# Expert-weight loads regrouped to one expert and 256 rows per tile, with matching contraction slices in the MoE stage

A Trainium2 kernel in Tile, reviewed for correctness before it was run.

## The reference

~~~python
import math
import jax, jax.numpy as jnp
from jax import lax
import numpy as np
D_MODEL = 1024
BATCH = 1
SEQ = 256
DEPTH = 1
HG_HEADS = 4
HG_DK = 128
HG_DV = 128
HG_KEY_WIDTH = HG_HEADS * HG_DK
HG_WIDTH = HG_HEADS * HG_DV
HG_CHUNK = 64
MB_HEADS = 8
MB_DH = 64
MB_WIDTH = MB_HEADS * MB_DH
MB_BLOCK = 256
MB_TOPK = 3
MB_QCHUNK = 16
REL_BUCKETS = 32
REL_MAX_DIST = 128
N_GROUPS = 4
EXPERTS_PER_GROUP = 8
N_EXPERTS = N_GROUPS * EXPERTS_PER_GROUP
TOP_K = 2
EXPERT_HIDDEN = 512
MOE_BLOCK = 128
DN_ALPHA = (2.0 * DEPTH) ** 0.25
DN_BETA = (8.0 * DEPTH) ** -0.25
NORM_EPS = 1e-5
IN_SIZES = (HG_KEY_WIDTH, HG_KEY_WIDTH, HG_WIDTH, HG_WIDTH, MB_WIDTH, MB_WIDTH, MB_WIDTH, D_MODEL, D_MODEL)
IN_COLS = sum(IN_SIZES)
kernel_name = 'hybrid_hgrn2_moba_hmoe_block'
def layer_norm(x, g, b):
    xf = x.astype(jnp.float32)
    mu = jnp.mean(xf, axis=-1, keepdims=True)
    xc = xf - mu
    var = jnp.mean(xc * xc, axis=-1, keepdims=True)
    return (xc * lax.rsqrt(var + NORM_EPS) * g.astype(jnp.float32) + b.astype(jnp.float32)).astype(x.dtype)
def hgrn2_mixer(q, f_logit, i, g, lb, norm_g):
    B, S, _ = q.shape
    nc = S // HG_CHUNK
    f32 = jnp.float32
    lb = lb.astype(f32)
    z = f_logit.astype(f32)
    log_f = jnp.log(lb + (1.0 - lb) * jax.nn.sigmoid(z))
    k = (1.0 - lb) * jax.nn.sigmoid(-z)
    qf = jax.nn.silu(q.astype(f32))
    vf = i.astype(f32)
    def to_chunks(t, dh):
        return t.reshape(B, nc, HG_CHUNK, HG_HEADS, dh).transpose(1, 0, 3, 2, 4)
    causal = jnp.tril(jnp.ones((HG_CHUNK, HG_CHUNK), dtype=bool))
    def chunk_step(state, inp):
        qc, kc, vc, lfc = inp
        b = jnp.cumsum(lfc, axis=2)
        o_inter = jnp.einsum('bhtk,bhkv->bhtv', qc * jnp.exp(b), state)
        rel = b[:, :, :, None, :] - b[:, :, None, :, :]
        decay = jnp.exp(jnp.where(causal[:, :, None], rel, -jnp.inf))
        scores = jnp.einsum('bhtk,bhtsk,bhsk->bhts', qc, decay, kc)
        o_intra = jnp.einsum('bhts,bhsv->bhtv', scores, vc)
        b_end = b[:, :, -1:, :]
        state = (jnp.exp(b_end[:, :, 0, :])[..., None] * state
                 + jnp.einsum('bhsk,bhsv->bhkv', kc * jnp.exp(b_end - b), vc))
        return state, o_inter + o_intra
    s0 = jnp.zeros((B, HG_HEADS, HG_DK, HG_DV), f32)
    _, o = lax.scan(chunk_step, s0, (to_chunks(qf, HG_DK), to_chunks(k, HG_DK),
                                     to_chunks(vf, HG_DV), to_chunks(log_f, HG_DK)))
    o = o.transpose(1, 0, 3, 2, 4).reshape(B, S, HG_HEADS, HG_DV)
    o = o * lax.rsqrt(jnp.mean(o * o, axis=-1, keepdims=True) + NORM_EPS)
    o = o.reshape(B, S, HG_WIDTH) * norm_g.astype(f32) * jax.nn.silu(g.astype(f32))
    return o.astype(q.dtype)
def t5_bucket(dist):
    max_exact = REL_BUCKETS // 2
    d = jnp.maximum(dist, 1).astype(jnp.float32)
    log_part = max_exact + (jnp.log(d / max_exact) / math.log(REL_MAX_DIST / max_exact)
                            * (REL_BUCKETS - max_exact)).astype(jnp.int32)
    return jnp.where(dist < max_exact, dist, jnp.minimum(log_part, REL_BUCKETS - 1))
def moba_mixer(q, k, v, rel_bias):
    B, S, _ = q.shape
    f32 = jnp.float32
    nb = -(-S // MB_BLOCK)
    s_pad = nb * MB_BLOCK
    k_sel = min(MB_TOPK, nb)
    scale = MB_DH ** -0.5
    def to_heads(t):
        t = jnp.pad(t, ((0, 0), (0, s_pad - S), (0, 0)))
        return t.reshape(B, s_pad, MB_HEADS, MB_DH).transpose(0, 2, 1, 3)
    qh, kh, vh = to_heads(q), to_heads(k), to_heads(v)
    kb = kh.reshape(B, MB_HEADS, nb, MB_BLOCK, MB_DH)
    vb = vh.reshape(B, MB_HEADS, nb, MB_BLOCK, MB_DH)
    k_mean = jnp.mean(kb, axis=3)
    gate = jnp.einsum('bhsd,bhnd->bhsn', qh, k_mean).astype(f32)
    pos = jnp.arange(s_pad)
    fully_past = jnp.arange(nb)[None, :] < (pos // MB_BLOCK)[:, None]
    gate = jnp.where(fully_past, gate, -jnp.inf)
    top_val, top_idx = lax.top_k(gate, k_sel)
    top_ok = jnp.isfinite(top_val)
    rb = rel_bias.astype(f32).T
    b_ix = jnp.arange(B)[:, None, None, None]
    h_ix = jnp.arange(MB_HEADS)[None, :, None, None]
    def attend(c):
        t0 = c * MB_QCHUNK
        tq = t0 + jnp.arange(MB_QCHUNK)
        qc = lax.dynamic_slice_in_dim(qh, t0, MB_QCHUNK, axis=2)
        idx = lax.dynamic_slice_in_dim(top_idx, t0, MB_QCHUNK, axis=2)
        ok = lax.dynamic_slice_in_dim(top_ok, t0, MB_QCHUNK, axis=2)
        kg = kb[b_ix, h_ix, idx]
        vg = vb[b_ix, h_ix, idx]
        kpos = idx[..., None] * MB_BLOCK + jnp.arange(MB_BLOCK)
        bucket = t5_bucket(tq[None, None, :, None, None] - kpos)
        s_past = (jnp.einsum('bhqd,bhqjkd->bhqjk', qc, kg).astype(f32) * scale
                  + rb[h_ix[..., None], bucket])
        s_past = jnp.where(ok[..., None], s_past, -jnp.inf).reshape(B, MB_HEADS, MB_QCHUNK, k_sel * MB_BLOCK)
        j0 = (t0 // MB_BLOCK) * MB_BLOCK
        k_own = lax.dynamic_slice_in_dim(kh, j0, MB_BLOCK, axis=2)
        v_own = lax.dynamic_slice_in_dim(vh, j0, MB_BLOCK, axis=2)
        dist_own = tq[:, None] - (j0 + jnp.arange(MB_BLOCK))[None, :]
        s_own = (jnp.einsum('bhqd,bhkd->bhqk', qc, k_own).astype(f32) * scale
                 + rb[:, t5_bucket(jnp.maximum(dist_own, 0))])
        s_own = jnp.where(dist_own >= 0, s_own, -jnp.inf)
        p = jax.nn.softmax(jnp.concatenate([s_past, s_own], axis=-1), axis=-1)
        p_past = p[..., :k_sel * MB_BLOCK].reshape(B, MB_HEADS, MB_QCHUNK, k_sel, MB_BLOCK).astype(vg.dtype)
        p_own = p[..., k_sel * MB_BLOCK:].astype(v_own.dtype)
        return (jnp.einsum('bhqjk,bhqjkd->bhqd', p_past, vg)
                + jnp.einsum('bhqk,bhkd->bhqd', p_own, v_own))
    o = lax.map(attend, jnp.arange(s_pad // MB_QCHUNK))
    o = o.transpose(1, 0, 3, 2, 4).reshape(B, s_pad, MB_WIDTH)[:, :S]
    return o
def hier_moe(x, w_group, b_group, w_expert, b_expert, w_gate_up, w_down):
    B, S, D = x.shape
    n_tok = B * S
    n_asg = n_tok * TOP_K
    f32 = jnp.float32
    xt = x.reshape(n_tok, D)
    g_logits = (xt @ w_group + b_group).astype(f32)
    grp = jnp.argmax(g_logits, axis=-1)
    p_grp = jnp.take_along_axis(jax.nn.softmax(g_logits, axis=-1), grp[:, None], axis=1)
    e_logits = (xt @ w_expert + b_expert).astype(f32).reshape(n_tok, N_GROUPS, EXPERTS_PER_GROUP)
    e_in_grp = jnp.take_along_axis(e_logits, grp[:, None, None], axis=1)[:, 0]
    top_v, top_i = lax.top_k(e_in_grp, TOP_K)
    weights = (jax.nn.softmax(top_v, axis=-1) * p_grp).reshape(n_asg)
    expert = (grp[:, None] * EXPERTS_PER_GROUP + top_i).reshape(n_asg)
    token = jnp.repeat(jnp.arange(n_tok), TOP_K)
    order = jnp.argsort(expert)
    e_s, tok_s, w_s = expert[order], token[order], weights[order]
    counts = jax.ops.segment_sum(jnp.ones((n_asg,), jnp.int32), expert, num_segments=N_EXPERTS)
    starts = jnp.cumsum(counts) - counts
    padded = (counts + MOE_BLOCK - 1) // MOE_BLOCK * MOE_BLOCK
    pad_end = jnp.cumsum(padded)
    pad_start = pad_end - padded
    dest = pad_start[e_s] + jnp.arange(n_asg) - starts[e_s]
    n_blk = -(-n_asg // MOE_BLOCK) + N_EXPERTS
    n_rows = n_blk * MOE_BLOCK
    x_buf = jnp.zeros((n_rows, D), x.dtype).at[dest].set(xt[tok_s])
    blk_expert = jnp.minimum(jnp.searchsorted(pad_end, jnp.arange(n_blk) * MOE_BLOCK, side='right'),
                             N_EXPERTS - 1)
    def expert_block(args):
        xb, e = args
        gate, up = jnp.split(xb @ w_gate_up[e], 2, axis=-1)
        return (jax.nn.silu(gate) * up) @ w_down[e]
    y_buf = lax.map(expert_block, (x_buf.reshape(n_blk, MOE_BLOCK, D), blk_expert)).reshape(n_rows, D)
    y = jnp.zeros((n_tok, D), x.dtype).at[tok_s].add(y_buf[dest] * w_s[:, None].astype(x.dtype))
    return y.reshape(B, S, D)
def setup_inputs(seed: int = 0) -> dict:
    key = jax.random.key(seed)
    ks = jax.random.split(key, 20)
    f32 = jnp.float32
    L = DEPTH
    def normal(k, shape, std):
        return jax.random.normal(k, shape, f32) * std
    col_scale = jnp.concatenate([jnp.full((n,), s, f32) for n, s in
                                 zip(IN_SIZES, (1.0, 1.0, DN_BETA, 1.0, 1.0, 1.0, DN_BETA, 1.0, 1.0))])
    return {
        'x': normal(ks[0], (BATCH, SEQ, D_MODEL), 1.0),
        'w_in': normal(ks[1], (L, D_MODEL, IN_COLS), D_MODEL ** -0.5) * col_scale,
        'b_in': normal(ks[2], (L, IN_COLS), 0.02),
        'lb_logits': normal(ks[3], (L + 1, HG_KEY_WIDTH), 0.5),
        'hg_norm_g': 1.0 + normal(ks[4], (L, HG_WIDTH), 0.1),
        'rel_bias': normal(ks[5], (REL_BUCKETS, MB_HEADS), 0.5),
        'w_proj_a': normal(ks[6], (L, HG_WIDTH, D_MODEL), DN_BETA * HG_WIDTH ** -0.5),
        'w_proj_b': normal(ks[7], (L, MB_WIDTH, D_MODEL), DN_BETA * MB_WIDTH ** -0.5),
        'w_out': normal(ks[8], (L, D_MODEL, D_MODEL), DN_BETA * D_MODEL ** -0.5),
        'ln1_g': 1.0 + normal(ks[9], (L, D_MODEL), 0.1),
        'ln1_b': normal(ks[10], (L, D_MODEL), 0.02),
        'w_group': normal(ks[11], (L, D_MODEL, N_GROUPS), D_MODEL ** -0.5),
        'b_group': normal(ks[12], (L, N_GROUPS), 0.01),
        'w_expert': normal(ks[13], (L, D_MODEL, N_EXPERTS), D_MODEL ** -0.5),
        'b_expert': normal(ks[14], (L, N_EXPERTS), 0.01),
        'w_gate_up': normal(ks[15], (L, N_EXPERTS, D_MODEL, 2 * EXPERT_HIDDEN), D_MODEL ** -0.5),
        'w_down': normal(ks[16], (L, N_EXPERTS, EXPERT_HIDDEN, D_MODEL), DN_BETA * EXPERT_HIDDEN ** -0.5),
        'ln2_g': 1.0 + normal(ks[17], (L, D_MODEL), 0.1),
        'ln2_b': normal(ks[18], (L, D_MODEL), 0.02),
    }
def reference(x, w_in, b_in, lb_logits, hg_norm_g, rel_bias, w_proj_a, w_proj_b, w_out, ln1_g, ln1_b,
              w_group, b_group, w_expert, b_expert, w_gate_up, w_down, ln2_g, ln2_b):
    split_at = [int(s) for s in np.cumsum(IN_SIZES)[:-1]]
    lower_bounds = jnp.cumsum(jax.nn.softmax(lb_logits.astype(jnp.float32), axis=0), axis=0)
    for l in range(DEPTH):
        h = x
        proj = h @ w_in[l] + b_in[l]
        hg_q, hg_f, hg_i, hg_g, mb_q, mb_k, mb_v, gate_a, gate_b = jnp.split(proj, split_at, axis=-1)
        y_a = hgrn2_mixer(hg_q, hg_f, hg_i, hg_g, lower_bounds[l], hg_norm_g[l]) @ w_proj_a[l]
        y_b = moba_mixer(mb_q, mb_k, mb_v, rel_bias) @ w_proj_b[l]
        mixed = (jax.nn.sigmoid(gate_a) * y_a + jax.nn.sigmoid(gate_b) * y_b) @ w_out[l]
        x = layer_norm(DN_ALPHA * h + mixed, ln1_g[l], ln1_b[l])
        ffn = hier_moe(x, w_group[l], b_group[l], w_expert[l], b_expert[l], w_gate_up[l], w_down[l])
        x = layer_norm(DN_ALPHA * x + ffn, ln2_g[l], ln2_b[l])
    return x
_drawn_inputs = setup_inputs
def setup_inputs(seed=0):
    import zlib
    import numpy as np
    out = dict(_drawn_inputs(seed))
    spreads = {}
    factors = {'b_in': 4.448,
     'lb_logits': 6.653,
     'hg_norm_g': 3.82,
     'rel_bias': 4.593,
     'b_group': 15.424,
     'b_expert': 22.48,
     'ln2_b': 2.925}
    for name, (base, spread) in spreads.items():
        noise = np.random.default_rng([zlib.crc32(name.encode()), seed]).standard_normal(out[name].shape)
        drawn = base * np.exp(spread * noise) if base else spread * noise
        out[name] = __import__('jax').numpy.asarray(drawn.astype(out[name].dtype))
    for name, factor in factors.items():
        out[name] = (out[name] * factor).astype(out[name].dtype)
    return out
~~~

## The kernel before

This version passed the check below.

Parts that the change does not touch are left out, as marked.

~~~python
import math
from contextlib import ExitStack
import numpy as np
import concourse.bass as bass
import concourse.tile as tile
from concourse import mybir
from concourse.masks import make_identity
from concourse._compat import with_exitstack
F32 = mybir.dt.float32
F32R = mybir.dt.float32r
I32 = mybir.dt.int32
U32 = mybir.dt.uint32
AF = mybir.ActivationFunctionType
ALU = mybir.AluOpType
AX = mybir.AxisListType
PSUM = bass.MemoryType.PSUM
P = 128
S = 256
D = 1024
KD = D // P
NT = S // P
HG = 4
MH = 8
DH = 64
NG = 4
EPG = 8
NE = 32
HID = 512
CAP = 32
NQ = NE // 4
EPS = 1e-5
ALPHA = 2.0 ** 0.25
NEG = -1.0e30
C_Q, C_F, C_I, C_G = 0, 512, 1024, 1536
C_MQ, C_MK, C_MV = 2048, 2560, 3072
C_GA, C_GB = 3584, 4608
NEXP = 24
N_SPL = 3
N_ACC = 15
E_SPL = 8
E_PART = 10
E_NEXT = 25
OVER_Q = 4
N_WARM = (6, 1, 1, 5, 0, 14, 4)
W_PL = (0, 1, 2, 3)
XHI, XLO, XS = 4, 5, 6
# ... lines 47 to 49 left out
E_PL = (19, 20, 21, 22, 23, 24, XS, H3, H4, M1, M2, M3, M4, XHI, XLO, OH, M5, 2, G1, 3, H2, 0, 1, G2)
@with_exitstack
def kernel_body(ctx: ExitStack, tc: tile.TileContext, x, w_in, b_in, rows_in, relb, w_proj_a, w_proj_b,
                             w_out, w_router, b_router, w_gate_up, w_down, out):
    nc = tc.nc
    x2, o2 = x[0], out[0]
    const = ctx.enter_context(tc.tile_pool(name="const", bufs=1))
    big = ctx.enter_context(tc.tile_pool(name="big", bufs=1))
    ps2 = ctx.enter_context(tc.tile_pool(name="ps2", bufs=2, space=PSUM))
    ps1 = ctx.enter_context(tc.tile_pool(name="ps1", bufs=4, space=PSUM))
    dram = ctx.enter_context(tc.tile_pool(name="dram", bufs=1, space=bass.MemoryType.DRAM))
    def place(i, name):
        t = big.tile([P, 2048], F32, tag=f"s{i}", name=name)
        return t[:, 0:1024], t[:, 1024:2048], t
    def part(i, name, dt=F32):
        return big.tile([P, 1024], dt, tag=f"m{i}", name=name)
    def big1(name):
        return ps1.tile([P, 512], F32, tag="ps1", name=name)
    def big2(name):
        return ps2.tile([P, 2, 512], F32, tag="ps2", name=name)
# ... lines 70 to 73 left out
    w_srcs = []
    for w, c0, n in ([(w_in[0], c, 2) for c in (C_Q, C_F, C_I, C_MQ, C_MK, C_MV, C_G, C_GA, C_GB)]
                     + [(w_proj_a[0], 0, 1), (w_proj_b[0], 0, 1)]
                     + [(w_in[0], c + 512, 2) for c in (C_GA, C_GB)]
                     + [(w_proj_a[0], 512, 1), (w_proj_b[0], 512, 1)]):
        w_srcs += [w[a * 512:(a + 1) * 512, c0:c0 + 512].rearrange("(a p) c -> p a c", p=P) for a in range(n)]
    w_srcs += [w_out[0, a * 512:(a + 1) * 512, c0:c0 + 512].rearrange("(a p) c -> p a c", p=P)
               for a in range(2) for c0 in (0, 512)]
    w_tiles = []
    def w_load(cuts=((0, 4),)):
        i = len(w_tiles)
        if i < len(w_srcs):
            t = place(W_PL[i % 4], "w_t")[2].rearrange("p (a c) -> p a c", a=4)
            w_tiles.append(t)
            for a, b in cuts:
                yield nc.sync.dma_start(t[:, a:b, :], w_srcs[i][:, a:b, :])
    def run(g):
        for _ in g:
            pass
    e_tiles = {}
    def e_place(i):
        i -= (i > E_SPL) + (i > E_PART)
        n = len(E_PL) - 1
        return E_PL[i] if i < n else (E_PL[:N_ACC] + E_PL[N_ACC + 1:])[(i - n) % n]
    def e_source(i):
        q, r = divmod(i, NEXP)
        src, k = (w_gate_up[0], r // 2) if r < 16 else (w_down[0], (r - 16) // 2)
        e0 = 4 * q + 2 * (r % 2)
        return src[e0:e0 + 2, k * P:(k + 1) * P, :].rearrange("e p c -> p e c")
    def e_halves(i, halves, ns=(0, 1)):
        ts = e_tiles.setdefault(i, [None] * 2)
        for n in ns:
            nc.sync.dma_start(halves[n], e_source(i)[:, n])
            ts[n] = halves[n]
    def e_get(i):
        q, r = divmod(i, NEXP)
        if i == E_SPL:
            e_halves(i, [part(n, "e_half") for n in (1, 2)])
            return
        if i == E_PART:
            p = place(E_PL[-1], "e_t")
            e_halves(i, (part(3, "e_half"), p[0]))
            e_halves(E_NEXT, (p[1],), (0,))
            return
        t = place(e_place(i), "e_t")
        if i == E_NEXT:
            e_halves(i, (None, t[0]), (1,))
        elif q == NQ - 1 and 16 <= r < 20:
            t = t[2].rearrange("p (e c) -> p e c", e=4)
            r0 = (r - 16) * P
            nc.sync.dma_start(t, w_down[0, 4 * q:4 * q + 4, r0:r0 + P, 0:512].rearrange("e p c -> p e c"))
            e_tiles[i] = [t[:, e, :] for e in range(4)]
        elif q == NQ - 1 and r >= 20:
            nk, w = (2, 256) if r < 22 else (4, 128)
            c0, k0 = (512, 2 * (r - 20)) if r < 22 else (768 + 128 * (r - 22), 0)
            t = t[2].rearrange("p (k e c) -> p k e c", k=nk, e=4)
            for k in range(nk):
                r0 = (k0 + k) * P
                nc.sync.dma_start(t[:, k], w_down[0, 4 * q:4 * q + 4, r0:r0 + P, c0:c0 + w].rearrange(
                    "e p c -> p e c"))
            e_tiles[i] = [[t[:, k, e, :] for e in range(4)] for k in range(nk)]
        else:
            t = t[2].rearrange("p (e c) -> p e c", e=2)
            nc.sync.dma_start(t, e_source(i))
            e_tiles[i] = [t[:, e, :] for e in range(2)]
    e_next = [0]
    def e_load(n=1):
        for _ in range(n):
            while e_next[0] in (E_SPL, E_PART):
                e_next[0] += 1
            e_get(e_next[0])
            e_next[0] += 1
    def e_tile(i):
        while e_next[0] <= i:
            e_load()
        return e_tiles[i]
    def e_rows(i, j):
        return [w[:, j * 512:(j + 1) * 512] for n in range(2) for w in e_tile(i + n)]
    xs = place(XS, "xs")[2].rearrange("p (t d) -> p t d", t=NT)
    def x_load(a, b):
        nc.sync.dma_start(xs[:, :, a:b], x2[:, a:b].rearrange("(t p) d -> p t d", p=P))
    x_load(0, 256)
    wl = [w_load(((0, 1), (1, 2), (2, 4))), w_load(((0, 2), (2, 4)))]
    next(wl[0])
    x_load(256, 512)
    run(wl[0])
    x_load(512, 1024)
    run(wl[1])
    NR = 88
    rows = const.tile([NR, P], F32, name="rows")
    nc.sync.dma_start(rows, rows_in)
    run(w_load())
    run(w_load())
    g1a, g1b, _ = place(G1, "front")
    relr = g1a[0:33, 0:MH + 384]
    nc.sync.dma_start(relr, relb)
    bib = part(3, "bib")
    bi, bv = bib[:, 0:512], bib[:, 512:1024]
    for dst, c0 in ((bi, C_I), (bv, C_MV)):
        src = b_in[0, c0:c0 + 512]
        nc.sync.dma_start(dst, bass.AP(tensor=src.tensor, offset=src.offset, ap=[[0, P], [1, 512]]))
    def keep_warm(n, a):
        pi = big1("pi")
# ... lines 177 to 180 left out
    ident = const.tile([P, P], F32, name="ident")
    make_identity(nc, ident)
    warm = const.tile([P, 1], F32, name="warm")
    nc.vector.memset(warm, 0.0)
    nc.scalar.activation(warm, warm, AF.Sigmoid)
    epsc = const.tile([P, 1], F32, name="epsc")
    nc.vector.memset(epsc, EPS)
    one = const.tile([P, 1], F32, name="one")
    nc.vector.memset(one, 1.0)
    ones = one.to_broadcast([P, P])
    wge = big.tile([P, KD, 40], F32, tag="oh1", name="wge")
    oh0 = big.tile([P, NT, P], F32, tag="oh0", name="oh0")
    stri = oh0[:, 1, :]
    nc.gpsimd.memset(stri, 1.0)
    nc.gpsimd.affine_select(stri, stri, pattern=[[1, P]], compare_op=ALU.is_gt, fill=0.0, base=0,
                            channel_multiplier=-1)
    mi = g1b[:, 0:128].bitcast(I32).rearrange("p (n c) -> p n c", n=4)
    masks = g1b[:, 128:320].bitcast(I32).rearrange("p (n c) -> p n c", n=6)
    nc.gpsimd.iota(mi[:, 0, :], pattern=[[0, 32]], base=0, channel_multiplier=1)
    nc.gpsimd.iota(mi[:, 1, :], pattern=[[1, 32]], base=0, channel_multiplier=0)
    LEVELS = (16, 8, 4, 2, 1)
    def make_masks():
# ... lines 203 to 211 left out
    iota_u = const.tile([P, 32], U32, name="iota_u")
    nc.gpsimd.iota(iota_u, pattern=[[1, 32]], base=0, channel_multiplier=0)
    grp_u = const.tile([P, 32], U32, name="grp_u")
# ... lines 215 to 218 left out
    iota1 = const.tile([P, 32], F32, name="iota1")
# ... lines 220 to 292 left out
    def x_part(k):
        pt = big1("pt")
        for kk in range(2):
            for t in range(NT):
                nc.tensor.transpose(pt[:, (kk * NT + t) * P:(kk * NT + t + 1) * P],
                                    xs[:, t, (k + kk) * P:(k + kk + 1) * P], ident)
        sl = slice((k % 4) * S, (k % 4) * S + 512)
        tc.keep_in_program_order(nc.scalar.activation(xT_hi[k // 4][:, sl], pt, AF.Copy))
        tc.keep_in_program_order(nc.vector.tensor_tensor(xT_lo[k // 4][:, sl], pt, xT_hi[k // 4][:, sl].bitcast(F32),
# ... lines 302 to 309 left out
    ps = ps_T()
    for k in range(KD):
        if k in (2, 4):
            x_part(k + 2)
        mm_T(ps, k, KD, xh, xl, *splits[k])
        split_next()
    n_used[0] = KD
    pb = big1("pb")
    nc.tensor.transpose(pb[:, 0:NR], rows, ident[0:NR, 0:NR])
    cols = const.tile([P, NR], F32, name="cols")
    nc.vector.tensor_copy(cols, pb[:, 0:NR])
    def bias_col(c):
        return cols[:, 32 + c // P:33 + c // P]
    def bias_cols(c, n):
        return cols[:, 32 + c // P:32 + c // P + n]
    g1_cols, b1_cols, ng_cols = cols[:, 0:8], cols[:, 8:16], cols[:, 84:88]
    lnr = rows[0:32]
    nb_f = const.tile([P, HG], F32, name="nb_f")
    nc.vector.tensor_scalar(nb_f, bias_cols(C_F, HG), -1.0, None, op0=ALU.mult)
    nb_q = const.tile([P, 4], F32, name="nb_q")
    nc.vector.tensor_scalar(nb_q, bias_cols(C_MQ, 4), DH ** -0.5, None, op0=ALU.mult)
    lbt = const.tile([P, 6, HG], F32, name="lbt")
    lb_m, lb_e, lb_s = lbt[:, 0, :], lbt[:, 1:3, :], lbt[:, 3, :]
    lb, oml = lbt[:, 4, :], lbt[:, 5, :]
    nc.vector.tensor_tensor(lb_m, cols[:, 76:80], cols[:, 80:84], op=ALU.max)
    nc.vector.tensor_tensor(lb_e, cols[:, 76:84].rearrange("p (l h) -> p l h", l=2),
                            lb_m[:, None, :].to_broadcast([P, 2, HG]), op=ALU.subtract)
    nc.scalar.activation(lb_e, lb_e, AF.Exp)
    nc.vector.tensor_tensor(lb_s, lbt[:, 1, :], lbt[:, 2, :], op=ALU.add)
    nc.vector.reciprocal(lb_s, lb_s)
    nc.vector.tensor_tensor(lb, lbt[:, 1, :], lb_s, op=ALU.mult)
    nc.vector.tensor_scalar(oml, lb, -1.0, 1.0, op0=ALU.mult, op1=ALU.add)
    prl = big1("prl")
    nc.tensor.matmul(prl[0:MH, 0:384], relr[:, 0:MH], relr[:, MH:MH + 384], start=True, stop=True)
    relt = g1a[0:MH, 512:896]
    nc.vector.tensor_copy(relt, prl[0:MH, 0:384])
    rel_d = dram.tile([MH, 384], F32, name="rel_d")
# ... lines 347 to 353 left out
    def q_out(ps):
        sg = scr
        for h in range(HG):
            nc.scalar.activation(h4(sg)[:, h, :], ps[:, h, :], AF.Sigmoid, bias=bias_col(C_Q + h * P))
            nc.vector.scalar_tensor_tensor(h4(q)[:, h, :], ps[:, h, :], bias_col(C_Q + h * P), h4(sg)[:, h, :],
                                           op0=ALU.add, op1=ALU.mult)
            yield
    def f_out(ps):
        for h in range(HG):
            nc.scalar.activation(h4(f)[:, h, :], ps[:, h, :], AF.Sigmoid, bias=bias_col(C_F + h * P))
            nc.scalar.activation(h4(kf)[:, h, :], ps[:, h, :], AF.Sigmoid, bias=nb_f[:, h:h + 1], scale=-1.0)
            nc.vector.tensor_scalar(h4(kf)[:, h, :], h4(kf)[:, h, :], oml[:, h:h + 1], None, op0=ALU.mult)
            nc.vector.tensor_scalar(h4(f)[:, h, :], h4(f)[:, h, :], oml[:, h:h + 1], lb[:, h:h + 1], op0=ALU.mult,
                                    op1=ALU.add)
            yield
    def rows_plus(dst, ps, row):
        for t in range(NT):
            nc.vector.tensor_tensor(dst[:, t, :], ps[:, t, :], row, op=ALU.add)
            yield
    after.append(q_out(ps))
# ... lines 374 to 376 left out
    def hgrn():
# ... lines 378 to 401 left out
        for m in (1, 2, 4, 8, 16, 32, 64):
# ... lines 403 to 421 left out
            nb = 1024 // (2 * m)
            def halves(t):
                return t.rearrange("p (n two m) -> p n two m", two=2, m=m)
            g2 = gm.rearrange("p (n two) -> p n two", two=2)
# ... lines 426 to 498 left out
    def moba():
# ... lines 500 to 508 left out
        ssum = const.tile([P, 3, 2, 4], F32, name="ssum")
        mxs = const.tile([P, 3, 2, 4], F32, name="mxs")
# ... lines 511 to 576 left out
    bge = const.tile([P, 40], F32, name="bge")
    nc.sync.dma_start(bge, bass.AP(tensor=b_router.tensor, offset=b_router.offset, ap=[[0, P], [1, 40]]))
    csum = const.tile([P, 40], F32, name="csum")
    def router():
# ... lines 581 to 594 left out
        yield
    def gate_out(ps, c0, sg, silu=False):
        for c in range(4):
            nc.scalar.activation(sg[:, c, :], ps[:, c, :], AF.Sigmoid, bias=bias_col(c0 + c * P))
# ... lines 599 to 664 left out
    bst = const.tile([P, NT, 4, 6], F32, name="bst")
    def residual(t, c0, c1, ps):
        nc.vector.scalar_tensor_tensor(hx[:, t, c0:c1], hx[:, t, c0:c1], ALPHA, ps, op0=ALU.mult, op1=ALU.add)
        for c in range(c0, c1, 256):
            nc.vector.bn_stats(bst[:, t, c // 256, :], hx[:, t, c:c + 256])
    smv = const.tile([P, 2 * NT, 8], F32, name="smv")
# ... lines 671 to 682 left out
    posm = const.tile([P, NT, NE], F32, name="posm")
    sel = const.tile([P, NT, NE], F32, name="sel")
    wsel = const.tile([P, NT, NE], F32, name="wsel")
    lg = const.tile([P, NT, 40], F32, name="lg")
    g8 = const.tile([P, NT, 8], F32, name="g8")
    gi = const.tile([P, NT, 8], U32, name="gi")
    el = const.tile([P, NT, 32], F32, name="el")
    e8 = const.tile([P, NT, 8], F32, name="e8")
    ei = const.tile([P, NT, 8], U32, name="ei")
    o12 = const.tile([P, NT, 2, 32], F32, name="o12")
    hTr = part(3, "hTr").rearrange("p (t k c) -> p t k c", t=NT, k=4)
    pg = []
    def h_T(t, k0, n):
        pt = big1("pt")
        for k in range(k0, k0 + n):
            nc.tensor.transpose(pt[:, (k - k0) * P:(k - k0 + 1) * P], hx[:, t, k * P:(k + 1) * P], ident)
        nc.scalar.activation(hTr[:, t, k0 % 4:k0 % 4 + n].rearrange("p a b -> p (a b)"), pt[:, 0:n * P], AF.Copy)
    def logits(t, k0, n):
        if not pg:
            pg.append(big2("pg"))
        for k in range(k0, k0 + n):
            nc.tensor.matmul(pg[0][:, t, 0:40], hTr[:, t, k % 4, :], wge[:, k, :], start=(k == 0),
                             stop=(k == KD - 1))
    def scale_logits(t, mu, rstd, nm):
        tc.keep_in_program_order(nc.vector.scalar_tensor_tensor(lg[:, t], csum, mu, pg[0][:, t, 0:40], op0=ALU.mult,
                                                                op1=ALU.add))
        nc.vector.scalar_tensor_tensor(lg[:, t], lg[:, t], rstd, bge, op0=ALU.mult, op1=ALU.add)
    def route(t):
        nc.vector.max(g8[:, t], lg[:, t, 0:8])
        nc.vector.max_index(gi[:, t], g8[:, t], lg[:, t, 0:8])
        nc.vector.tensor_tensor(el[:, t], grp_u, gi[:, t, 0:1].to_broadcast([P, 32]), op=ALU.not_equal)
        nc.vector.scalar_tensor_tensor(el[:, t], el[:, t], NEG, lg[:, t, 8:40], op0=ALU.mult, op1=ALU.add)
        nc.vector.max(e8[:, t], el[:, t])
        nc.vector.max_index(ei[:, t], e8[:, t], el[:, t])
        nc.vector.tensor_tensor(o12[:, t], iota_u[:, None, :].to_broadcast([P, 2, 32]),
                                ei[:, t, 0:2, None].to_broadcast([P, 2, 32]), op=ALU.is_equal)
        nc.vector.tensor_tensor(sel[:, t], o12[:, t, 0, :], o12[:, t, 1, :], op=ALU.add)
        pp = big1("pp")
        nc.tensor.matmul(pp[:, 0:32], stri, sel[:, t], start=True, stop=(t == 0))
        if t:
            nc.tensor.matmul(pp[:, 0:32], ones, sel[:, 0], start=False, stop=True)
        nc.vector.scalar_tensor_tensor(posm[:, t], pp[:, 0:32], 1.0, sel[:, t], op0=ALU.add, op1=ALU.mult)
    def norm1(t):
        mu, rstd, nm = st1[t]
        tc.keep_in_program_order(nc.scalar.activation(hx[:, t], hx[:, t], AF.Identity, bias=nm, scale=rstd))
    st1 = {}
    def stats1(t):
# ... lines 730 to 732 left out
    def work(i):
        if i == len(xg_t) < 2:
            xg_t.append(part(i, f"xg{i}").rearrange("p (k c) -> p k c", k=KD))
            if i:
                oh_t.append(big.tile([P, NT, P], F32, tag="oh1", name="oh1"))
        return {"oh": oh_t[i % 2], "xg": xg_t[i % 2], "wT": i % 2}
    def v3(ap, n):
        return ap.rearrange("p (j c) -> p j c", c=n)
    xg_put = []
    def gather(pos_of, idx, tl, groups=(range(0, 4), range(4, 8))):
        oh, xg = tl["oh"], tl["xg"]
        n = idx.shape[-1]
        j = P // n
        banks = [big1("px") for g in groups]
        def pick(b, k, t):
            g = groups[b]
            dst = banks[b][:, (k - g[0]) * P:(k - g[0] + 1) * P]
            nc.tensor.matmul(dst, hx[:, t, k * P:(k + 1) * P], oh[:, t, :], start=(k == g[0] and t == 0),
                             stop=(k == g[-1] and t == 1), skip_group_check=True)
            return dst
        def rows_of(t):
            return nc.vector.tensor_tensor(v3(oh[:, t, :], n), pos_of(t)[:, :, None].to_broadcast([P, j, n]),
                                           idx[:, None, :].to_broadcast([P, j, n]), op=ALU.is_equal)
        rows_of(0)
        yield
        for b in (0, 1):
            for k in groups[b]:
                pick(b, k, 0)
        rows_of(1)
        for b, g in enumerate(groups):
            if b == 1:
                for c in range(2, len(groups)):
                    for k in groups[c]:
                        pick(c, k, 0)
            for k, pk in [(k, pick(b, k, 1)) for k in g]:
                if k % 2:
                    xg_put[:] = [nc.vector.tensor_scalar(xg[:, k, :], pk, g1_cols[:, k:k + 1], b1_cols[:, k:k + 1],
                                                         op0=ALU.mult, op1=ALU.add)]
                else:
                    nc.scalar.activation(xg[:, k, :], pk, AF.Identity, bias=b1_cols[:, k:k + 1],
                                         scale=g1_cols[:, k:k + 1])
            yield
    def places_of(q, tl, **kw):
        return gather(lambda t: posm[:, t, 4 * q:4 * q + 4], iota1, tl, **kw)
    pso = [big2("psN") for j in range(2)]
    def out_mm(j, t, k, cur, c0=0, c1=512):
        mm_N(pso[j][:, t, c0:c1], t, k, KD, mh, ml, *[x_[:, c0:c1] for x_ in cur], skip=True)
    for a in range(2):
        for j in range(2):
            last = (a, j) == (1, 1)
            kept = []
            for k in range(4 * a, 4 * a + 4):
                cur = chunk()
                beside()
                for t in range(NT):
                    if last and t == 1 and k >= KD - N_SPL:
                        kept.append((k, cur))
                    else:
                        out_mm(j, t, k, cur)
                if last and k == 4:
                    h_T(0, 0, 4)
                if last and k == 5:
                    h_T(1, 0, 4)
            if (a, j) == (1, 0):
                for t in range(NT):
                    residual(t, 0, 512, pso[0][:, t, :])
            if a == 0 and j == 0:
                while after:
                    spend(after)
# ... lines 802 to 813 left out
    e_get(E_SPL)
    assert e_next[0] == E_NEXT and len(splits) == 4 * len(w_srcs)
    h_T(1, 4, 2)
    logits(0, 4, 4)
# ... lines 818 to 832 left out
    ngt = const.tile([P, NT, 24], F32, name="ngt")
    def token_weights():
        for t in range(NT):
# ... lines 836 to 839 left out
            nc.scalar.activation(sp, d, AF.Sigmoid)
            nc.scalar.activation(sn, d, AF.Sigmoid, scale=-1.0)
            nc.scalar.activation(w12[:, 0:1], ng[:, 16:17], AF.Sigmoid)
            nc.scalar.activation(w12[:, 1:2], ng[:, 16:17], AF.Sigmoid, scale=-1.0)
            nc.vector.reciprocal(sn, sn)
            nc.vector.tensor_tensor(sp, sp, sn, op=ALU.mult)
            nc.vector.tensor_reduce(ng[:, 17:18], sp, axis=AX.X, op=ALU.add)
            nc.vector.reciprocal(ng[:, 17:18], ng[:, 17:18])
            nc.vector.tensor_scalar(w12, w12, ng[:, 17:18], None, op0=ALU.mult)
            nc.vector.tensor_scalar(wsel[:, t, :], o12[:, t, 0, :], w12[:, 0:1], None, op0=ALU.mult)
            nc.vector.scalar_tensor_tensor(wsel[:, t, :], o12[:, t, 1, :], w12[:, 1:2], wsel[:, t, :], op0=ALU.mult,
                                           op1=ALU.add)
    ybt = []
    def y_tile():
# ... lines 854 to 857 left out
    def h_tile():
        if not hwt:
            hwt.append(part(3, "hw"))
        return hwt[0]
    def hT_of(k):
        return h_tile()[:, k * P:(k + 1) * P]
    def wT_of(i):
        return h_tile()[:, 512 + 256 * (i % 2):768 + 256 * (i % 2)]
    def weigh(w_of, n, tl):
        oh, wT = tl["oh"], wT_of(tl["wT"])
        for t in range(NT):
            nc.gpsimd.tensor_tensor(v3(oh[:, t, :], n), v3(oh[:, t, :], n),
                                    w_of(t)[:, :, None].to_broadcast([P, P // n, n]), op=ALU.mult)
        pw = big1("pw")
        for t in range(NT):
            nc.tensor.transpose(pw[:, t * P:(t + 1) * P], oh[:, t, :], ident)
        nc.scalar.activation(wT, pw[:, 0:NT * P], AF.Copy)
    def act_T(gu):
        sg = y_tile()[:, 0:512]
        nc.scalar.activation(sg, gu[:, 0, :], AF.Sigmoid)
        nc.vector.tensor_tensor(sg, gu[:, 0, :], sg, op=ALU.mult)
        nc.vector.tensor_tensor(sg, gu[:, 1, :], sg, op=ALU.mult)
        ph = big1("ph")
        for k in range(4):
            nc.tensor.transpose(ph[:, k * P:(k + 1) * P], sg[:, k * P:(k + 1) * P], ident)
        nc.scalar.activation(h_tile()[:, 0:512], ph, AF.Copy)
    def y_out(py):
        yb = y_tile()
        nc.scalar.activation(yb[:, 0:512], py[:, 0, :], AF.Copy)
        nc.vector.tensor_copy(yb[:, 512:1024], py[:, 1, :])
    def combine(wT, c0=0, c1=1024):
        for c in range(c0, c1, 512):
            sl = slice(c, min(c + 512, c1))
            for t in range(NT):
                pc = big1("pc")[:, 0:sl.stop - sl.start]
                nc.tensor.matmul(pc, wT[:, t * P:(t + 1) * P], y_tile()[:, sl], start=True, stop=True)
                nc.vector.tensor_tensor(acc[t][:, sl], acc[t][:, sl], pc, op=ALU.add)
    def weigh_quad(q, tl):
        weigh(lambda t: wsel[:, t, 4 * q:4 * q + 4], 32, tl)
    def spread(r):
        pr = big1("pr")
        for k in range(4):
            nc.tensor.matmul(pr[:, k * P:(k + 1) * P], ident[0:32, r + k:r + k + 1].to_broadcast([32, P]), lnr,
                             start=True, stop=True, skip_group_check=True)
        return pr
    cnt = const.tile([1, 40], I32, name="cnt_i")
    cmax = const.tile([1, 8], F32, name="cmax")
    acc = []
    def late():
        acc.extend(place(E_PL[N_ACC], "acc")[0:2])
        for j in range(2):
            sl = slice(j * 512, (j + 1) * 512)
            pr, pb_ = spread(4 * j), spread(8 + 4 * j)
            for t in range(NT):
                nc.vector.scalar_tensor_tensor(acc[t][:, sl], hx[:, t, sl], ALPHA, pr, op0=ALU.mult, op1=ALU.mult)
                nc.vector.scalar_tensor_tensor(acc[t][:, sl], pb_, ALPHA, acc[t][:, sl], op0=ALU.mult, op1=ALU.add)
        cnt_ps = big1("cnt")
        for t in range(NT):
# ... lines 916 to 919 left out
    pe = const.tile([P, NT, 2], F32, name="pe")
    def overflow():
        cmx = nc.values_load(cnt[0:1, 32:33], min_val=0, max_val=S)
        tl = work(1)
        iov = o12.rearrange("p t a b -> p (t a b)")
        with tc.If(cmx > CAP):
            with tc.For_i(0, NE) as e:
                ce = nc.values_load(cnt[0:1, bass.ds(e, 1)], min_val=0, max_val=S)
                for g in range(2):
                    with tc.If(ce > CAP + g * P):
                        places(iov, CAP + 1 + g * P)
                        nc.vector.tensor_copy(pe[:, :, 0:1], posm[:, :, bass.ds(e, 1)])
                        nc.vector.tensor_copy(pe[:, :, 1:2], wsel[:, :, bass.ds(e, 1)])
                        xg, wT = tl["xg"], wT_of(tl["wT"])
                        for _ in gather(lambda t: pe[:, t, 0:1], iov, tl):
                            pass
                        weigh(lambda t: pe[:, t, 1:2], P, tl)
                        gu = big2("gu")
                        for k in range(KD):
                            for j in range(2):
                                w = y_tile()[:, j * 512:(j + 1) * 512]
                                nc.gpsimd.dma_start(w, w_gate_up[0, bass.ds(e, 1), k * P:(k + 1) * P,
                                                               j * 512:(j + 1) * 512].rearrange("e p c -> p (e c)"))
                                nc.tensor.matmul(gu[:, j, :], xg[:, k, :], w, start=(k == 0), stop=(k == KD - 1))
                        act_T(gu)
                        py = big2("py")
                        xw = xg.rearrange("p k c -> p (k c)")
                        for k in range(4):
                            for j in range(2):
                                w = xw[:, j * 512:(j + 1) * 512]
                                nc.gpsimd.dma_start(w, w_down[0, bass.ds(e, 1), k * P:(k + 1) * P,
                                                            j * 512:(j + 1) * 512].rearrange("e p c -> p (e c)"))
                                nc.tensor.matmul(py[:, j, :], hT_of(k), w, start=(k == 0), stop=(k == 3))
                        y_out(py)
                        combine(wT)
            places(iota1, 1)
    def by_expert(dst, xT, ws, first, last, pin=False):
        for e in range(4):
            sl = slice(32 * e, 32 * e + 32)
            ins = nc.tensor.matmul(dst[sl], xT[:, sl], ws[e], start=first, stop=last, skip_group_check=True)
            if e == 0 and pin:
                tc.keep_in_program_order(ins)
        return ins.ins
    pending = False
    for q in range(NQ):
        tl = work(q)
        n0 = q * NEXP
        if q == OVER_Q:
            combine(wT_of(q - 1))
            pending = False
            overflow()
        gu = big2("gu")
        for k in range(KD):
            if q == 0 and k == 0:
                next(feed)
                with tc.issue_after(xg_put[0].ins):
                    token_weights()
            elif q == 0 and k == 2:
                with tc.issue_after(ins):
                    run(feed)
            for j in range(2):
                ins = by_expert(gu[:, j, :], tl["xg"][:, k, :], e_rows(n0 + 2 * k, j), k == 0, k == KD - 1,
                                pin=q == 0 and j == 0)
            if k == 1 and pending:
                combine(wT_of(q - 1))
                pending = False
            if k == 4 and q + 1 < NQ:
                with tc.issue_after(ins):
                    run(places_of(q + 1, work(q + 1)))
                if q:
                    weigh_quad(q + 1, work(q + 1))
            if k == 5 and q == NQ - 1:
                lg2, lb2, _ = place(e_place(NQ * NEXP), "ln2")
                for r, dst in ((16, lg2), (24, lb2)):
                    for a in range(2):
                        nc.scalar.activation(dst[:, a * 512:(a + 1) * 512], spread(r + 4 * a), AF.Copy)
        act_T(gu)
        if q == 0:
            late()
            weigh_quad(0, tl)
            weigh_quad(1, work(1))
        py = big2("py")
        if q < NQ - 1:
            for k in range(4):
                for j in range(2):
                    by_expert(py[:, j, :], hT_of(k), e_rows(n0 + 16 + 2 * k, j), k == 0, k == 3)
            y_out(py)
            pending = True
        else:
            for k in range(4):
                by_expert(py[:, 0, :], hT_of(k), e_tile(n0 + 16 + k), k == 0, k == 3)
    bs2 = wT_of(NQ)[:, 0:96].rearrange("p (t n c) -> p t n c", t=NT, n=8)
    def stats_of(c0, c1):
        for t in range(NT):
            for c in range(c0, c1, 128):
                nc.vector.bn_stats(bs2[:, t, c // 128, :], acc[t][:, c:c + 128])
    pw2 = big2("pw2")
    for j in range(2):
        nc.tensor.matmul(pw2[:, j, :], ident, lb2[:, j * 512:(j + 1) * 512], start=True, stop=False)
    def gained(c0, c1):
        nc.vector.tensor_tensor(acc[1][:, c0:c1], acc[1][:, c0:c1], lg2[:, c0:c1], op=ALU.mult)
    yb = y_tile()
    nc.scalar.activation(yb[:, 0:512], py[:, 0, :], AF.Copy)
    wT = wT_of(NQ - 1)
    done = 0
    for c0, c1, loads in ((512, 768, (20, 21)), (768, 896, (22,)), (896, D, (23,))):
        pc_ = big1("py_c")
        ws = [w for r in loads for w in e_tile(n0 + r)]
        for k in range(4):
            by_expert(pc_[:, 0:c1 - c0], hT_of(k), ws[k], k == 0, k == 3)
            if k == 1:
                combine(wT, done, c0)
                stats_of(done, c0)
                gained(done, c0)
                done = c0
            if k < 3 and c0 < 896:
                keep_warm(N_WARM[4], ident)
        nc.scalar.activation(yb[:, c0:c1], pc_[:, 0:c1 - c0], AF.Copy)
    combine(wT, done, D)
    stats_of(done, D)
    def halves():
        for j in range(2):
            yield j, slice(j * 512, (j + 1) * 512)
    def store(t, sl):
        nc.sync.dma_start(o2[t * P:(t + 1) * P, sl], acc[t][:, sl])
    gained(896, D)
    _, rstd1, nm1 = stats(bs2[:, 1], NT + 1)
    after_stats = tc.issue_after(last_stat[0].ins)
    mu, rstd, _ = stats(bs2[:, 0], NT)
    dg = hT_of(0)
    nc.scalar.activation(dg, ident, AF.Copy, scale=nm1)
    keep_warm(N_WARM[5], ident)
    for j, sl in halves():
        nc.tensor.matmul(pw2[:, j, :], dg, lg2[:, sl], start=False, stop=True)
    with after_stats:
        for j, sl in halves():
            nc.vector.scalar_tensor_tensor(acc[0][:, sl], acc[0][:, sl], mu, lg2[:, sl], op0=ALU.subtract,
                                           op1=ALU.mult)
            nc.vector.scalar_tensor_tensor(acc[0][:, sl], acc[0][:, sl], rstd, lb2[:, sl], op0=ALU.mult, op1=ALU.add)
            store(0, sl)
        for j, sl in halves():
            nc.vector.scalar_tensor_tensor(acc[1][:, sl], acc[1][:, sl], rstd1, pw2[:, j, :], op0=ALU.mult,
                                           op1=ALU.add)
            store(1, sl)
_INS = ["x", "w_in", "b_in", "rows", "relb", "w_proj_a", "w_proj_b", "w_out", "w_router", "b_router", "w_gate_up",
        "w_down"]
def _bucket_rows():
    rows = np.zeros((33, 384), np.float32)
    for j in range(384):
        dist = 255 - j
        if dist < 0:
            rows[32, j] = NEG
        elif dist < 16:
            rows[dist, j] = 1.0
        else:
            rows[min(16 + int(math.log(dist / 16) / math.log(8) * 16), 31), j] = 1.0
    return rows
def _layout(i):
    def r(n):
        return np.asarray(i[n]).reshape(-1, P)
    i["rows"] = np.concatenate([r(n) for n in ("ln1_g", "ln1_b", "ln2_g", "ln2_b", "b_in", "lb_logits", "hg_norm_g")])
    rel = np.concatenate([np.asarray(i["rel_bias"]), np.ones((1, MH), np.float32)])
    i["relb"] = np.concatenate([rel, _bucket_rows()], axis=1)
    wg, we = np.asarray(i["w_group"])[0], np.asarray(i["w_expert"])[0]
    i["w_router"] = np.concatenate([wg, np.zeros((D, 8 - NG), np.float32), we], axis=1)
    i["b_router"] = np.concatenate([np.asarray(i["b_group"])[0], np.full(8 - NG, -3.0e38, np.float32),
                                    np.asarray(i["b_expert"])[0]])
    return [np.ascontiguousarray(i[n]) for n in _INS]
def kernel(**inputs):
    import concourse.bacc as _bacc
    from concourse.bass_utils import run_bass_kernel_spmd as _run
    nc = _bacc.Bacc("TRN2", target_bir_lowering=False, num_devices=1, dynamic_dma_scratch_size=256)
    arrays, args = {}, []
    for name, a in zip(_INS, _layout(dict(inputs))):
        arrays[f"in_{name}_dram"] = a
        args.append(nc.dram_tensor(f"in_{name}_dram", a.shape, mybir.dt.from_np(a.dtype), kind="ExternalInput").ap())
    args.append(nc.dram_tensor("out_0_dram", (1, S, D), F32, kind="ExternalOutput").ap())
# ... lines 1097 to 1101 left out
~~~

## The change

Each expert-weight tile used to hold 128 rows for two experts. It now holds 256 consecutive rows of one expert, two adjacent rows per partition, so each partition reads one contiguous 8 KiB run from DRAM. The contraction slice `k` therefore becomes every second row of a 256-row block, which `part_of(k)` expresses. The token gather, the hidden transpose, the last quad's split loads and the overflow path all use the same slices, and permuted copies of `ln1_g` and `ln1_b` are added to `rows`.

~~~diff
--- before.py
+++ after.py
@@ -94,17 +94,19 @@
     def e_place(i):
         i -= (i > E_SPL) + (i > E_PART)
         n = len(E_PL) - 1
         return E_PL[i] if i < n else (E_PL[:N_ACC] + E_PL[N_ACC + 1:])[(i - n) % n]
+    def part_of(k):
+        c = 256 * (k // 2) + k % 2
+        return slice(c, c + 255, 2)
     def e_source(i):
         q, r = divmod(i, NEXP)
-        src, k = (w_gate_up[0], r // 2) if r < 16 else (w_down[0], (r - 16) // 2)
-        e0 = 4 * q + 2 * (r % 2)
-        return src[e0:e0 + 2, k * P:(k + 1) * P, :].rearrange("e p c -> p e c")
+        src, b = (w_gate_up[0], r // 4) if r < 16 else (w_down[0], (r - 16) // 4)
+        return src[4 * q + r % 4, 256 * b:256 * b + 256, :].rearrange("(p s) c -> p (s c)", s=2)
     def e_halves(i, halves, ns=(0, 1)):
         ts = e_tiles.setdefault(i, [None] * 2)
         for n in ns:
-            nc.sync.dma_start(halves[n], e_source(i)[:, n])
+            nc.sync.dma_start(halves[n], e_source(i)[:, n * 1024:(n + 1) * 1024])
             ts[n] = halves[n]
     def e_get(i):
         q, r = divmod(i, NEXP)
         if i == E_SPL:
@@ -119,24 +121,21 @@
         if i == E_NEXT:
             e_halves(i, (None, t[0]), (1,))
         elif q == NQ - 1 and 16 <= r < 20:
             t = t[2].rearrange("p (e c) -> p e c", e=4)
-            r0 = (r - 16) * P
-            nc.sync.dma_start(t, w_down[0, 4 * q:4 * q + 4, r0:r0 + P, 0:512].rearrange("e p c -> p e c"))
+            nc.sync.dma_start(t, w_down[0, 4 * q:4 * q + 4, part_of(r - 16), 0:512].rearrange("e p c -> p e c"))
             e_tiles[i] = [t[:, e, :] for e in range(4)]
         elif q == NQ - 1 and r >= 20:
             nk, w = (2, 256) if r < 22 else (4, 128)
             c0, k0 = (512, 2 * (r - 20)) if r < 22 else (768 + 128 * (r - 22), 0)
             t = t[2].rearrange("p (k e c) -> p k e c", k=nk, e=4)
             for k in range(nk):
-                r0 = (k0 + k) * P
-                nc.sync.dma_start(t[:, k], w_down[0, 4 * q:4 * q + 4, r0:r0 + P, c0:c0 + w].rearrange(
+                nc.sync.dma_start(t[:, k], w_down[0, 4 * q:4 * q + 4, part_of(k0 + k), c0:c0 + w].rearrange(
                     "e p c -> p e c"))
             e_tiles[i] = [[t[:, k, e, :] for e in range(4)] for k in range(nk)]
         else:
-            t = t[2].rearrange("p (e c) -> p e c", e=2)
-            nc.sync.dma_start(t, e_source(i))
-            e_tiles[i] = [t[:, e, :] for e in range(2)]
+            nc.sync.dma_start(t[2], e_source(i))
+            e_tiles[i] = t[0:2]
     e_next = [0]
     def e_load(n=1):
         for _ in range(n):
             while e_next[0] in (E_SPL, E_PART):
@@ -146,10 +145,10 @@
     def e_tile(i):
         while e_next[0] <= i:
             e_load()
         return e_tiles[i]
-    def e_rows(i, j):
-        return [w[:, j * 512:(j + 1) * 512] for n in range(2) for w in e_tile(i + n)]
+    def e_rows(i, k, j):
+        return [e_tile(i + 4 * (k // 2) + e)[k % 2][:, j * 512:(j + 1) * 512] for e in range(4)]
     xs = place(XS, "xs")[2].rearrange("p (t d) -> p t d", t=NT)
     def x_load(a, b):
         nc.sync.dma_start(xs[:, :, a:b], x2[:, a:b].rearrange("(t p) d -> p t d", p=P))
     x_load(0, 256)
@@ -158,9 +157,9 @@
     x_load(256, 512)
     run(wl[0])
     x_load(512, 1024)
     run(wl[1])
-    NR = 88
+    NR = 104
     rows = const.tile([NR, P], F32, name="rows")
     nc.sync.dma_start(rows, rows_in)
     run(w_load())
     run(w_load())
@@ -322,8 +321,9 @@
         return cols[:, 32 + c // P:33 + c // P]
     def bias_cols(c, n):
         return cols[:, 32 + c // P:32 + c // P + n]
     g1_cols, b1_cols, ng_cols = cols[:, 0:8], cols[:, 8:16], cols[:, 84:88]
+    g1_parts, b1_parts = cols[:, 88:96], cols[:, 96:104]
     lnr = rows[0:32]
     nb_f = const.tile([P, HG], F32, name="nb_f")
     nc.vector.tensor_scalar(nb_f, bias_cols(C_F, HG), -1.0, None, op0=ALU.mult)
     nb_q = const.tile([P, 4], F32, name="nb_q")
@@ -746,9 +746,9 @@
         banks = [big1("px") for g in groups]
         def pick(b, k, t):
             g = groups[b]
             dst = banks[b][:, (k - g[0]) * P:(k - g[0] + 1) * P]
-            nc.tensor.matmul(dst, hx[:, t, k * P:(k + 1) * P], oh[:, t, :], start=(k == g[0] and t == 0),
+            nc.tensor.matmul(dst, hx[:, t, part_of(k)], oh[:, t, :], start=(k == g[0] and t == 0),
                              stop=(k == g[-1] and t == 1), skip_group_check=True)
             return dst
         def rows_of(t):
             return nc.vector.tensor_tensor(v3(oh[:, t, :], n), pos_of(t)[:, :, None].to_broadcast([P, j, n]),
@@ -765,13 +765,13 @@
                     for k in groups[c]:
                         pick(c, k, 0)
             for k, pk in [(k, pick(b, k, 1)) for k in g]:
                 if k % 2:
-                    xg_put[:] = [nc.vector.tensor_scalar(xg[:, k, :], pk, g1_cols[:, k:k + 1], b1_cols[:, k:k + 1],
-                                                         op0=ALU.mult, op1=ALU.add)]
+                    xg_put[:] = [nc.vector.tensor_scalar(xg[:, k, :], pk, g1_parts[:, k:k + 1],
+                                                         b1_parts[:, k:k + 1], op0=ALU.mult, op1=ALU.add)]
                 else:
-                    nc.scalar.activation(xg[:, k, :], pk, AF.Identity, bias=b1_cols[:, k:k + 1],
-                                         scale=g1_cols[:, k:k + 1])
+                    nc.scalar.activation(xg[:, k, :], pk, AF.Identity, bias=b1_parts[:, k:k + 1],
+                                         scale=g1_parts[:, k:k + 1])
             yield
     def places_of(q, tl, **kw):
         return gather(lambda t: posm[:, t, 4 * q:4 * q + 4], iota1, tl, **kw)
     pso = [big2("psN") for j in range(2)]
@@ -878,9 +878,9 @@
         nc.vector.tensor_tensor(sg, gu[:, 0, :], sg, op=ALU.mult)
         nc.vector.tensor_tensor(sg, gu[:, 1, :], sg, op=ALU.mult)
         ph = big1("ph")
         for k in range(4):
-            nc.tensor.transpose(ph[:, k * P:(k + 1) * P], sg[:, k * P:(k + 1) * P], ident)
+            nc.tensor.transpose(ph[:, k * P:(k + 1) * P], sg[:, part_of(k)], ident)
         nc.scalar.activation(h_tile()[:, 0:512], ph, AF.Copy)
     def y_out(py):
         yb = y_tile()
         nc.scalar.activation(yb[:, 0:512], py[:, 0, :], AF.Copy)
@@ -937,18 +937,18 @@
                         gu = big2("gu")
                         for k in range(KD):
                             for j in range(2):
                                 w = y_tile()[:, j * 512:(j + 1) * 512]
-                                nc.gpsimd.dma_start(w, w_gate_up[0, bass.ds(e, 1), k * P:(k + 1) * P,
+                                nc.gpsimd.dma_start(w, w_gate_up[0, bass.ds(e, 1), part_of(k),
                                                                j * 512:(j + 1) * 512].rearrange("e p c -> p (e c)"))
                                 nc.tensor.matmul(gu[:, j, :], xg[:, k, :], w, start=(k == 0), stop=(k == KD - 1))
                         act_T(gu)
                         py = big2("py")
                         xw = xg.rearrange("p k c -> p (k c)")
                         for k in range(4):
                             for j in range(2):
                                 w = xw[:, j * 512:(j + 1) * 512]
-                                nc.gpsimd.dma_start(w, w_down[0, bass.ds(e, 1), k * P:(k + 1) * P,
+                                nc.gpsimd.dma_start(w, w_down[0, bass.ds(e, 1), part_of(k),
                                                             j * 512:(j + 1) * 512].rearrange("e p c -> p (e c)"))
                                 nc.tensor.matmul(py[:, j, :], hT_of(k), w, start=(k == 0), stop=(k == 3))
                         y_out(py)
                         combine(wT)
@@ -977,9 +977,9 @@
             elif q == 0 and k == 2:
                 with tc.issue_after(ins):
                     run(feed)
             for j in range(2):
-                ins = by_expert(gu[:, j, :], tl["xg"][:, k, :], e_rows(n0 + 2 * k, j), k == 0, k == KD - 1,
+                ins = by_expert(gu[:, j, :], tl["xg"][:, k, :], e_rows(n0, k, j), k == 0, k == KD - 1,
                                 pin=q == 0 and j == 0)
             if k == 1 and pending:
                 combine(wT_of(q - 1))
                 pending = False
@@ -1001,9 +1001,9 @@
         py = big2("py")
         if q < NQ - 1:
             for k in range(4):
                 for j in range(2):
-                    by_expert(py[:, j, :], hT_of(k), e_rows(n0 + 16 + 2 * k, j), k == 0, k == 3)
+                    by_expert(py[:, j, :], hT_of(k), e_rows(n0 + 16, k, j), k == 0, k == 3)
             y_out(py)
             pending = True
         else:
             for k in range(4):
@@ -1076,9 +1076,11 @@
     return rows
 def _layout(i):
     def r(n):
         return np.asarray(i[n]).reshape(-1, P)
-    i["rows"] = np.concatenate([r(n) for n in ("ln1_g", "ln1_b", "ln2_g", "ln2_b", "b_in", "lb_logits", "hg_norm_g")])
+    i["rows"] = np.concatenate([r(n) for n in ("ln1_g", "ln1_b", "ln2_g", "ln2_b", "b_in", "lb_logits", "hg_norm_g")]
+                               + [r(n).reshape(4, P, 2).transpose(0, 2, 1).reshape(8, P)
+                                  for n in ("ln1_g", "ln1_b")])
     rel = np.concatenate([np.asarray(i["rel_bias"]), np.ones((1, MH), np.float32)])
     i["relb"] = np.concatenate([rel, _bucket_rows()], axis=1)
     wg, we = np.asarray(i["w_group"])[0], np.asarray(i["w_expert"])[0]
     i["w_router"] = np.concatenate([wg, np.zeros((D, 8 - NG), np.float32), we], axis=1)
~~~

## The check

The check is the build for the chip, then a run in the instruction-level simulator with its race detector on. The run must end, and the outputs must be finite and agree with the reference within bounds. The ways it can end:

A. it passes
B. a data race: two accesses to the same memory (SBUF, PSUM or DRAM) that nothing orders, a PSUM bank conflict among them
C. a semaphore race: a wait that different increments can meet, or an increment or clear that is not ordered with a wait and can change what the wait sees
D. deadlock or hang: instructions wait on each other for ever, whether the build finds the cycle, the simulator stops, or the run times out
E. NaN or inf turns up in an output or on the way
F. wrong values: finite, but they differ from the reference by more than the check allows
G. a read of memory that was never written or still holds another tile's data, or an access out of bounds
H. the build refuses the kernel: no space, an operand or instruction that the hardware rules do not allow, or a check of the builder such as low-precision accumulation
I. the chip stops the program with an error

## The review, before the run

**Index algebra.** `part_of(k)` starts at `256*(k//2) + k%2`, stops 255 later and steps by 2, which is 128 indices. The largest stops are 1024 for k=7 of D and 512 for k=3 of the hidden width, so both stay in bounds. `"(p s) c -> p (s c)"` with s=2 puts row 256b+2p+s at partition p, columns s*1024 onward. `e_rows` picks tile `i + 4*(k//2) + e`, half `k%2`. For gate-up, r = 4b+e gives `r // 4` = b and `r % 4` = e. For down, 16 is a multiple of 4, so the same mapping holds. Safe.

**Both sides of each contraction.** `xg[:, k]` comes from `hx[:, t, part_of(k)]`. `hT_of(k)` comes from `sg[:, part_of(k)]`. The users of `hT_of` in the down products are the ordinary quads, the last quad (r 16–19 and 20–23) and `overflow()`, and all now load matching rows. `ws[k]` for r=20, 21 gives k=0..3 in order. Safe.

**Affine columns.** `reshape(4, P, 2).transpose(0, 2, 1).reshape(8, P)` makes row 2b+s hold index 256b+2p+s. The earlier rows are 32+44+8+4 = 88, so columns 88:96 and 96:104 are correct. The router keeps natural order through `g1_cols`. The transpose of 104 rows fits `pb`.

**Split tile 8 (`E_SPL`).** Its halves sit in m1 and m2. At q=0, k=4, `work(1)` takes m1 for `xg1` before k=5 is traced. If the m1 half were needed at k=5, this would be a slot cycle. The m1 half is s=0, read only at k=4; the s=1 half in m2 is read at k=5. m2 is next taken by `y_tile()` in `act_T`, after k=7. Safe.

**Split tile 10 (`E_PART`).** The m3 half is read at k=4 and the other half at k=5. m3 next becomes `hw`, first written in `act_T`. The tile is now needed one step earlier. Its load is not in the visible lines, but no point between k=4 and the old use at k=5 could trace it. It waits on earlier holders such as `hTr`, not on expert matmuls.

**Tile 25 (`E_NEXT`).** Half 0 is in the G2 slot and is read at q=1, k=0. Half 1 is in tile 0's old slot and is read at k=1. Each half is written before it is read, and the unwritten half of that slot's tile is never read.

**Rotation.** Tiles are now held for two steps in groups of four. In steady state a load reuses the slot of the tile 23 earlier, at least five groups back, so no use waits on a later release. `ln2` takes the slot of tile 169 (q=7, r=1), last read at k=1, while `ln2` is placed at k=5.

**`acc` against tile 17.** `late()` is traced before the down matmuls that still read tile 17, so the `acc` writes wait for them. The last reader moves from k=0 to k=1. Those matmuls need only `hT`, preloaded tiles 16–19 and a `ps2` bank. They need nothing from `acc` or from the `ps1` tiles of `late()`, so no cycle forms.

**PSUM.** Start flags and 32-partition destinations in `by_expert` are unchanged. Each quadrant and bank still has one start at k=0.

**Operand rules.** Step-2 fp32 reads in matmul and transpose keep the partition on dim 0 and stay 4-byte aligned, consistent with the Trainium skill's "SBUF — State Buffer". DRAM slices keep a contiguous last dim.

**Space.** `cols` grows from 352 to 416 bytes per partition. If the hidden constants give 25 big slots, those and four half slots take 216 KiB. The visible small tiles come to about 7.6 KiB, with 256 bytes of DMA scratch. About 192 bytes of the 224 KiB remain, which is tight but fits.

**Numerics.** Only the order of fp32 sums changes; routing is computed before it.

The least trusted place is the slot reuse around m1, m2 and tile 17, followed by the SBUF margin and support for stepped slices beside `bass.ds`.

A 87%, B 1%, C 1%, D 3%, E 1%, F 2%, G 1%, H 4%, I 0%.

Forecast: A.

## The result

The version passed the check. It also gave the right result on a Trainium2 chip.

## Which parts matter

Each of these was run through the same check:

- the change without its part at lines 123 to 138 (from `r0 = (r - 16) * P`) of the kernel before: gave wrong values ("output 0 (1, 256, 1024): relative error 6.126e-02 (under 2e-2 is asked for); farthest at (0, 174, 94): -0.6523755788803101 for 0.2317495048046112")
- the change without its part at lines 882 to 950 (from `nc.tensor.transpose(ph[:, k * P:(k + 1) * P], sg[:, k * P:(k + 1) * P]`) of the kernel before: gave wrong values ("output 0 (1, 256, 1024): relative error 1.707e-01 (under 2e-2 is asked for); farthest at (0, 12, 451): 2.778228282928467 for 1.4981052875518799")

## Why

**One permutation, applied to both operands.** Up to fp32 rounding, a contraction gives the same sum in any row order, provided both operands use that order. The new load `rearrange("(p s) c -> p (s c)", s=2)` puts row 256b + 2p + s on partition p, half s. `part_of(k)` names the same rows: it starts at `256 * (k // 2) + k % 2`, steps by 2 and covers 128 indices. `e_rows` picks tile `i + 4 * (k // 2) + e` and half `k % 2`, which agrees with `r // 4` and `r % 4` in `e_source`.

**The hidden transpose.** The run without the part from line 882 to line 950 gave a relative error of 1.707e-01 against a bound of 2e-2. In that version `act_T` transposes plain 128-column slices while the down weights arrive interleaved, so every quad pairs hidden units with the wrong rows. The part also holds the two loads in `overflow()`. The run does not separate the two, and nothing shown says whether any expert exceeded `CAP`.

**The last quad's split loads.** The run without the part from line 123 to line 138 gave 6.126e-02. That part also holds the ordinary `else` branch. By reading, the old form of that branch should be equivalent: it views the tile as two runs of 1024 columns, which are the same two halves, and the build did not refuse its 3-D destination against the new 2-D source. The error should therefore come from the loads for `r >= 16` in the last quad, left in natural order while `hT_of(k)` is strided. Restoring only the `else` branch was not run. A smaller error fits a fault confined to four experts' down product.

**Gather and affine columns.** `pick` reads `hx[:, t, part_of(k)]`, so almost every partition holds another feature, and the scale and shift must follow. The `reshape(4, P, 2).transpose(0, 2, 1).reshape(8, P)` rows land at 88:96 and 96:104, because 32 + 44 + 8 + 4 = 88. Using `g1_cols` there would scale features by other features' gains, giving finite wrong values (not run).

**The split tiles in quad 0.** At k=4 `e_rows` reads half 0 of tiles 8 and 10, in m1 and m3. At k=5 it reads half 1, in m2 and in the G2 slot. `work(1)` places `xg1` in m1 after the k=4 matmuls in code order, so its holder comes first. m2 and m3 are not visibly taken again before `act_T`, which follows k=7.

**Tile 17 and `acc`.** `E_PL[N_ACC]` is the slot of tile 17, which is now read at down steps k=0 and k=1. The waiter, the first `acc` write in `late()`, stands earlier in code than the holder's last reader, the k=1 matmul. That matmul needs `hT`, loaded tiles and a `ps2` bank, and nothing from `late()`. The old kernel had the same shape with its last read at k=0, and it passed.

**Rotation.** From tile 48 on, a load reuses the slot of the tile 23 earlier, five or six groups of four back. Every reader of the old tile stands before the new load in code. Tile 192's place, used for `ln2`, was held by tile 169, which is quad 7, r=1, last read at k=1. `ln2` is placed at k=5.

**What stays open.** The gather, the permuted columns and the slot timings have no run of their own. The space margin is not shown; that the tiles fit rests on the build having succeeded.

## On a chip

A simulator pass does not by itself show the stepped fp32 operands and the 8 KiB row loads on silicon; here the chip run also gave the right result, though no timing is shown. Whether the `overflow()` branch was taken in either run depends on the routing counts, so its changed loads may remain untested; this rests on the code, `tc.If(cmx > CAP)`.

## The review in hindsight

The forecast was right. The step that decided it was "Both sides of each contraction", which listed every producer and user of the permuted index: `xg`, `hT_of`, ordinary quads, the split loads of the last quad and `overflow()`. The two runs with a part left out broke exactly this pairing and gave wrong values. The check of the permuted affine columns completed it.

One statement was not shown: "If the m1 half were needed at k=5, this would be a slot cycle." In that case the `xg1` write, traced at k=4, would wait for a matmul later in code. The matmul does not read `xg1`, but in quad 0 the first matmul of each k with `j == 0` is pinned by `tc.keep_in_program_order(ins)`, whose exact rule is not shown, so a cycle is neither established nor excluded. The review's own paragraph on `acc` describes a similar arrangement that the old kernel passed with, but the down matmuls there are not pinned.

The SBUF estimate of about 192 spare bytes rested on a guess at left-out constants. It was marked conditional, and the build settled that the kernel fits.

## What to carry to other kernels

When a load changes which rows sit on which partition, list every operand that meets those rows in a contraction, and every per-partition column applied to them, special paths included. Leaving one consumer in the old order can give finite wrong values: here 6.126e-02 for a part holding the last quad's loads, and 1.707e-01 for a part holding the hidden transpose. Then recount the last reader of each tile, since regrouping can move it even when the slots stay the same.
